# A change to a kernel

A Trainium2 kernel in Tile. Each change is traced through the code before it is run; then its result is given, and at the end why.

## The inputs

From the reference program:

~~~python
D_MODEL = 1024
BATCH = 1
SEQ = 1024
DEPTH = 1
HEAD_DIM = 64
HEADS_PER_GROUP = 8
DILATED_GROUPS = ((128, 1), (512, 4), (2048, 16))
N_GROUPS = len(DILATED_GROUPS)
N_ATTN_HEADS = N_GROUPS * HEADS_PER_GROUP
ATTN_W = N_ATTN_HEADS * HEAD_DIM
ATTN_OUT_W = HEADS_PER_GROUP * HEAD_DIM
BLOCK = 128
REL_BUCKETS = 32
REL_MAX_DISTANCE = 2048
CONV_CHANNELS = D_MODEL
CONV_WIDTH = 31
FFN_HIDDEN = -(-8 * D_MODEL // (3 * 256)) * 256
IN_W = 3 * ATTN_W + 2 * CONV_CHANNELS + 2 * D_MODEL
RMS_EPS = 1e-6
LN_EPS = 1e-5
NEG_INF = -1e30
kernel_name = "hybrid_dilated_attn_conformer_conv_gated_block"
_drawn_inputs = setup_inputs
def setup_inputs(seed: int = 0) -> dict:
    key = jax.random.key(seed)
    ks = jax.random.split(key, 20)
    f32 = jnp.float32
    def nrm(k, shape, scale):
        return jax.random.normal(k, shape, f32) * scale
    def gain(k, shape):
        return 1.0 + 0.05 * jax.random.normal(k, shape, f32)
    return {
        "x": jax.random.normal(ks[0], (BATCH, SEQ, D_MODEL), f32),
        "rel_bias_table": nrm(ks[1], (REL_BUCKETS, N_ATTN_HEADS), 0.2),
        "g_pre_mix": gain(ks[2], (DEPTH, D_MODEL)),
        "w_in": nrm(ks[3], (DEPTH, D_MODEL, IN_W), D_MODEL ** -0.5),
        "b_glu": nrm(ks[4], (DEPTH, 2 * CONV_CHANNELS), 0.02),
        "w_dw": nrm(ks[5], (DEPTH, CONV_WIDTH, CONV_CHANNELS), CONV_WIDTH ** -0.5),
        "b_dw": nrm(ks[6], (DEPTH, CONV_CHANNELS), 0.02),
        "g_conv_ln": gain(ks[7], (DEPTH, CONV_CHANNELS)),
        "b_conv_ln": nrm(ks[8], (DEPTH, CONV_CHANNELS), 0.02),
        "w_conv_out": nrm(ks[9], (DEPTH, CONV_CHANNELS, D_MODEL), CONV_CHANNELS ** -0.5),
        "b_conv_out": nrm(ks[10], (DEPTH, D_MODEL), 0.02),
        "w_attn_out": nrm(ks[11], (DEPTH, ATTN_OUT_W, D_MODEL), ATTN_OUT_W ** -0.5),
        "w_mix_out": nrm(ks[12], (DEPTH, D_MODEL, D_MODEL), D_MODEL ** -0.5),
        "g_post_mix": gain(ks[13], (DEPTH, D_MODEL)),
        "g_pre_ffn": gain(ks[14], (DEPTH, D_MODEL)),
        "w_ffn_in": nrm(ks[15], (DEPTH, D_MODEL, 2 * FFN_HIDDEN), D_MODEL ** -0.5),
        "w_ffn_out": nrm(ks[16], (DEPTH, FFN_HIDDEN, D_MODEL), FFN_HIDDEN ** -0.5),
        "g_post_ffn": gain(ks[17], (DEPTH, D_MODEL)),
    }
def setup_inputs(seed=0):
    import zlib
    import numpy as np
    out = dict(_drawn_inputs(seed))
    spreads = {}
    factors = {'b_glu': 3.046, 'b_conv_ln': 3.637}
    for name, (base, spread) in spreads.items():
        noise = np.random.default_rng([zlib.crc32(name.encode()), seed]).standard_normal(out[name].shape)
        drawn = base * np.exp(spread * noise) if base else spread * noise
        out[name] = __import__('jax').numpy.asarray(drawn.astype(out[name].dtype))
    for name, factor in factors.items():
        out[name] = (out[name] * factor).astype(out[name].dtype)
    return out
~~~

## The kernel

This version passes the check below. Parts that the changes do not touch are left out, as marked.

~~~python
from contextlib import ExitStack
from collections import deque
import math
import concourse.bass as bass
import concourse.tile as tile
from concourse import mybir
from concourse._compat import with_exitstack
F32 = mybir.dt.float32
# ... lines 9 to 14 stand in the diff
H = 512
FF = 2816
FT = FF // 128
TAPS = 31
DILS = (1, 4, 8)
SPAN = 128
NEG = -1e30
# ... lines 22 to 35 stand in the diff
NPAR = C_POSTF + 8
def f(ap):
    return ap.bitcast(F32)
class Build:
    def __init__(self, ctx, tc, aps):
        self.tc, self.nc = tc, tc.nc
        self.__dict__.update(aps)
        self.small = ctx.enter_context(tc.tile_pool(name="small", bufs=1))
        self.pool = ctx.enter_context(tc.tile_pool(name="big", bufs=1))
        self.pctx = None
        self.dram = ctx.enter_context(tc.tile_pool(name="dr", bufs=1, space=bass.MemoryType.DRAM))
        ctx.enter_context(tc.manual_schedule())
        self.uid = 0
        self.gens = []
        self.raw, self.hl, self.pieces, self.plan = {}, {}, deque(), {}
        self.jobs, self.sent, self.queued = [], 0, 0
        self.wsplit = self.nc.vector
    def slot(self, dt=F32, shape=None):
        self.uid += 1
        return self.pool.tile(shape or [128, 1024], dt, tag="b", bufs=NSLOT, name=f"b{self.uid}")
    def half(self, dt=F32):
        self.uid += 1
        return self.pool.tile([128, 512], dt, tag="c", bufs=NHALF, name=f"c{self.uid}")
    def banks(self, **tags):
# ... lines 60 to 63 left out
        self.psum = self.pctx.enter_context(self.tc.tile_pool(
            name=f"ps{self.uid}", bufs=1, space=bass.MemoryType.PSUM, reuse_waits="tile"))
        self.tags = tags
    def bank(self, tag="g"):
        self.uid += 1
        return self.psum.tile([128, 512], F32, tag=tag, bufs=self.tags[tag], name=f"p{self.uid}")
# ... lines 70 to 72 left out
    def bg(self, g):
        e = [g, 0]
        self.gens.append(e)
        return e
    ticks = 0
    def tick(self):
# ... lines 79 to 83 left out
        for e in list(self.gens):
# ... lines 85 to 89 left out
            except StopIteration:
                self.gens.remove(e)
    fine, RATE, credit = None, RV, 0
    def beat(self):
# ... lines 94 to 96 left out
        while self.credit >= 1 and self.fine is not None:
# ... lines 98 to 100 left out
    def finish(self, e):
        if e in self.gens:
            for _ in e[0]:
                pass
            self.gens.remove(e)
# ... lines 106 to 108 left out
    def flush(self, i):
        while any(p[0] <= i for p in self.pieces):
            self.one_piece()
    def load_ahead(self, i):
        while self.sent < min(len(self.jobs), i + 1):
            j = self.sent
            src, n, _ = self.jobs[j]
            self.raw[j] = self.slot()
            self.nc.sync.dma_start(self.raw[j][:, :n], src)
            self.sent += 1
    def part(self, i, c):
        nc = self.nc
        n = self.jobs[i][1]
        s = slice(c * n // 2, (c + 1) * n // 2)
        if c == 0:
            self.hl[i] = (self.slot(F32R), self.slot(F32R))
        hi, lo = self.hl[i]
        r = self.raw[i]
        nc.scalar.copy(hi[:, s], r[:, s])
        (nc.vector if c == 0 else self.wsplit).tensor_tensor(lo[:, s], r[:, s], f(hi[:, s]), op=OP.subtract)
        if c == 1:
            del self.raw[i]
    def both(self, x):
        hi, lo = self.slot(F32R), self.slot(F32R)
        self.nc.scalar.copy(hi, x)
        self.wsplit.tensor_tensor(lo, x, f(hi), op=OP.subtract)
        return hi, lo
    def quarters(self, i, c):
# ... lines 137 to 142 left out
        add = self.wsplit.tensor_tensor
        l, r = slice(0, H), slice(H, 2 * H)
# ... lines 145 to 147 left out
        elif c == 1:
# ... lines 149 to 151 left out
        elif c == 2:
            h, w = self.both(self.s12)
            o["S1"], o["S2"] = (h[:, l], w[:, l]), (h[:, r], w[:, r])
        elif c == 3:
# ... lines 156 to 159 left out
        elif c == 4:
# ... lines 161 to 163 left out
        else:
            x = self.slot(F32R)
            nc.scalar.copy(x[:, l], a22)
            add(x[:, r], a22, f(x[:, l]), op=OP.subtract)
            o["A22"] = (x[:, l], x[:, r])
            del self.raw[i], self.raw[i - 1], self.hl[i]
    def queue_split(self, i):
        while self.queued < min(self.sent, i + 1):
            j = self.queued
            if self.jobs[j][2] == "row2":
                for c in range(3):
                    self.pieces.append((j, lambda j=j, c=c: self.quarters(j, c)))
            elif self.jobs[j][2] != "row1":
                for c in range(2):
                    self.pieces.append((j, lambda j=j, c=c: self.part(j, c)))
            self.queued += 1
    ahead = 0
    def weights(self, i):
        J = self.jobs
        def after(j):
            j += 1
            while j + 1 < len(J) and J[j + 1][2] in ("second", "row2"):
                j += 1
            return j
        j = after(i - 1) if i == 0 or J[i][2] not in ("second", "row2") else i
        j = after(j)
        j += self.ahead
        self.load_ahead(after(j))
# ... lines 192 to 194 left out
    def timed(self, now, then, load, split):
# ... lines 196 to 198 left out
        self.plan.setdefault(self.ticks + load, []).append(lambda: self.load_ahead(then[-1]))
        self.plan.setdefault(self.ticks + split, []).append(lambda: self.queue_split(then[-1]))
        return [self.hl.pop(i) for i in now]
    def pair(self, i):
# ... lines 203 to 208 left out
        if n < len(J) and J[n][2] == "row1":
            todo += [(LD, lambda: self.load_ahead(n + 1))]
            todo += [(k, lambda c=c: self.quarters(n + 1, c)) for c, k in enumerate(PC)]
            self.queued = n + 2
        elif n < len(J):
            todo += [(5, lambda: self.load_ahead(n + 1)), (20, lambda: self.queue_split(n + 1))]
        for k, s in todo:
            self.plan.setdefault(t + k, []).append(s)
        return self.hl[i]
    def unit(self, w, rhs, nk):
        nc = self.nc
        ps = self.bank()
        hi, lo = w
        for kt in range(nk):
            a, b = rhs(kt)
            s = slice(kt * 128, (kt + 1) * 128)
            nc.tensor.matmul(ps, hi[:, s], a, start=kt == 0, stop=False)
            self.beat()
            nc.tensor.matmul(ps, hi[:, s], b, start=False, stop=False)
            self.beat()
            nc.tensor.matmul(ps, lo[:, s], a, start=False, stop=kt == nk - 1)
# ... lines 230 to 232 left out
    def prod(self, ps, w, rhs, first, last):
        nc = self.nc
        hi, lo = w
        for kt in range(4):
            a, b = rhs[kt]
            s = slice(kt * 128, (kt + 1) * 128)
            nc.tensor.matmul(ps, hi[:, s], a, start=first and kt == 0, stop=False, skip_group_check=True)
            nc.tensor.matmul(ps, hi[:, s], b, start=False, stop=False, skip_group_check=True)
            nc.tensor.matmul(ps, lo[:, s], a, start=False, stop=kt == 3, skip_group_check=True)
            self.tick()
    def winograd(self, W, T, f11, f12, f21, f22):
        nc = self.nc
        X, Z = self.bank(), self.bank()
        x1, x2, v1 = self.half(), self.half(), self.half()
        self.prod(X, W["A11"], T["B11"], True, False)
        nc.scalar.copy(x1, X)
        self.prod(Z, W["A12"], T["B21"], True, True)
        rest = f11(Z, x1)
        Z = x1 = None
        self.prod(X, W["S2"], T["T2"], False, False)
        nc.scalar.copy(x2, X)
        V = self.bank()
        if rest:
            rest()
        self.prod(V, W["S1"], T["T1"], True, False)
        nc.scalar.copy(v1, V)
        self.prod(X, W["S3"], T["T3"], False, False)
        rest = f22(X, v1)
        v1 = None
        self.prod(V, W["S4"], T["B22"], False, True)
        if rest:
            rest()
        rest = f12(V, x2)
        V = x2 = None
        self.prod(X, W["A22"], T["T4"], False, True)
        if rest:
            rest()
        f21(X)
    def quarter_sums(self, B, blocks):
        nc = self.nc
        T = {n: [] for n in ("T1", "T2", "T3", "T4")}
        def keep(name, x):
            x = self.split(x, H)
            T[name].append((x[:, :H], x[:, H:]))
        last = None
        for i in range(4):
# ... lines 279 to 282 left out
            if last is not None:
                keep("T4", last)
                last = None
# ... lines 286 to 291 left out
            last = t1
# ... lines 293 to 296 left out
        last = None
        T["B11"], T["B21"], T["B22"] = blocks
        self.T = T
    def rstd(self, acc, n, eps_col):
        nc = self.nc
        nt = n // 128
        ps = self.bank("s")
# ... lines 304 to 306 left out
        st = self.tiny(8, "st", 2)
# ... lines 308 to 323 left out
    def consts(self):
# ... lines 325 to 327 left out
        self.ident = self.small.tile([128, 128], F32, name="ident")
# ... lines 329 to 343 left out
    def bias_lines(self):
        nc = self.nc
        self.rep = []
        def load(g):
            oh = self.slot()
            nc.sync.dma_start(oh[0:33, :384], self.p_onehot[g])
            return oh
        nxt = load(0)
        yield 10
        for g in range(3):
            oh, nxt = nxt, load(g + 1) if g < 2 else None
# ... lines 355 to 367 left out
    def bias_tile(self, g, hp):
        nc = self.nc
        bt = self.half()
        rep = self.rep[g]
        base = rep.offset + 2 * hp * 128 * 384
        nc.sync.dma_start(bt.rearrange("p (h c) -> p h c", h=2),
                          bass.AP(tensor=rep.tensor, offset=base + 127,
                                  ap=[[383, 128], [128 * 384, 2], [1, 256]]))
        return bt
    def start(self, jobs):
# ... lines 378 to 384 left out
        for hf in range(2):
# ... lines 386 to 391 left out
        for kt in range(2, KT):
# ... lines 393 to 395 left out
        self.hH, self.hL, acc = [], [], None
        for kt in range(KT):
            hi, lo = self.slot(F32R), self.slot(F32R)
# ... lines 399 to 412 left out
            self.hH.append(hi)
            self.hL.append(lo)
        for i in jobs:
            del self.raw[i]
        self.load_ahead(jobs[-1] + 2)
        self.queue_split(jobs[-1] + 2)
        norm = self.rstd(acc, T, self.eps_rms)
        pb = None
        for kt in range(KT):
            s = slice(kt * 128, (kt + 1) * 128)
            for i in range(n):
                for a, b in ((W[i][0], self.hH), (W[i][0], self.hL), (W[i][1], self.hH)):
                    for hf in range(2):
                        nc.tensor.matmul(banks[i][hf], a[:, s], b[kt][:, hf * H:(hf + 1) * H],
                                         start=kt == 0 and a is W[i][0] and b is self.hH,
                                         stop=kt == KT - 1 and a is W[i][1])
                self.tick()
            if kt == KT - 3:
                next(norm)
            if kt == KT - 2:
# ... lines 433 to 437 left out
        for hf in range(2):
            nc.scalar.copy(self.rs[:, hf * H:(hf + 1) * H], pb[hf])
        self.xs = xs
        return banks
    def renorm(self):
        nc = self.nc
        nh, nl = [], []
        for kt in range(KT + 1):
            if kt < KT:
                nh.append(self.slot(F32R))
                x = self.xs[kt]
                nc.vector.scalar_tensor_tensor(x, x, self.col(C_PRE + kt), self.rs, op0=OP.mult, op1=OP.mult)
                nc.scalar.copy(nh[kt], x)
                yield 1
            if kt:
                nl.append(self.slot(F32R))
                nc.vector.tensor_tensor(nl[-1], self.xs[kt - 1], f(nh[kt - 1]), op=OP.subtract)
                yield 2
        self.new = nh, nl
    def h_rhs(self, hf):
        s = slice(hf * H, (hf + 1) * H)
        return lambda kt: (self.hH[kt][:, s], self.hL[kt][:, s])
    def gate_out(self, j, sg, hf, ps, raw):
        nc = self.nc
        s = sg[:, hf * H:(hf + 1) * H]
        if raw:
            nc.vector.tensor_tensor(s, ps, self.rs[:, hf * H:(hf + 1) * H], op=OP.mult)
            ps = s
        nc.scalar.activation(s, ps, AF.Sigmoid, bias=self.col(C_BG + j))
    def glu_out(self, j, sg, hf, ps, raw):
        nc = self.nc
        s = sg[:, hf * H:(hf + 1) * H]
        if raw:
            t = self.half()
            nc.vector.tensor_tensor(t, ps, self.rs[:, hf * H:(hf + 1) * H], op=OP.mult)
            ps = t
        nc.vector.scalar_tensor_tensor(s, ps, self.col(C_BU + j), s, op0=OP.add, op1=OP.mult)
    def gate(self, j, job, raw=False):
        w = self.weights(job)
        sg = self.slot()
        for hf in range(2):
            self.gate_out(j, sg, hf, self.unit(w, self.h_rhs(hf), KT), raw)
        return sg
    def glu(self, j, job, sg, raw=False):
        w = self.weights(job)
        for hf in range(2):
            self.glu_out(j, sg, hf, self.unit(w, self.h_rhs(hf), KT), raw)
# ... lines 485 to 487 left out
    def conv_consts(self):
# ... lines 489 to 493 left out
        nc.vector.tensor_scalar(self.bias2, self.par[:, C_BDW:C_BDW + 8], 2.0, None, op0=OP.mult)
    def conv(self):
# ... lines 496 to 501 left out
        nxt = fetch(0)
        yield 0
        for b in range(8):
            while self.un <= b:
                yield 0
            u = nxt
# ... lines 508 to 510 left out
            nxt = None
            x = u.rearrange("p (m e) -> p e m", e=2)
            s = self.half()
            nc.vector.tensor_tensor(s, x[:, 0], x[:, 1], op=OP.add)
            src = (x[:, 0], x[:, 1], s)
            A = [self.bank("cv") for _ in range(3)]
            for j in range(16):
                if j == 8 and b < 7 and self.un > b + 1:
                    nxt = fetch(b + 1)
                w = (self.lag(b, 2 * j), self.lag(b, 2 * j + 1) if j < 15 else None,
                     self.pairs[:, b, j:j + 1] if j < 15 else self.lag(b, 30))
                for i in range(3):
                    if w[i] is None:
                        continue
                    if j == 0 and i == 1:
                        nc.vector.tensor_scalar(A[i], src[i], w[i], None, op0=OP.mult)
                    elif j == 0:
                        nc.vector.tensor_scalar(A[i], src[i], w[i], self.col(C_BDW + b) if i == 0 else
                                                self.bias2[:, b:b + 1], op0=OP.mult, op1=OP.add)
                    else:
                        nc.vector.scalar_tensor_tensor(A[i][:, j:], src[i][:, :H - j], w[i], A[i][:, j:],
                                                       op0=OP.mult, op1=OP.add)
                    yield self.conv_gap
            u = x = src = None
            o = self.slot()
            nc.scalar.copy(s, A[0])
            nc.scalar.copy(o[:, 0:1], A[0][:, 0:1])
# ... lines 538 to 540 left out
            nc.vector.tensor_tensor(o[:, H:], A[2], s, op=OP.subtract)
# ... lines 542 to 554 left out
    def half_out(self, dst, hf, x):
        self.nc.sync.dma_start(dst[:, hf * H:(hf + 1) * H], x)
    def glu_pair(self, j, job):
# ... lines 558 to 568 left out
        def f12(z, x):
            nc.vector.tensor_tensor(x, z, x, op=OP.add)
            def rest():
                sigmoid(x)
                nc.vector.scalar_tensor_tensor(x, s[1], -1.0, x, op0=OP.mult, op1=OP.mult)
# ... lines 574 to 576 left out
        def f21(x):
            u = self.half()
            nc.scalar.activation(u, x, AF.Identity, scale=-1.0, bias=self.col(C_BU + j))
            nc.vector.tensor_tensor(u, u, s[0], op=OP.mult)
            self.half_out(self.d_u[j], 0, u)
            self.un = j + 1
        self.winograd(self.pair(job), self.T, f11, f12, f21, f22)
    def gate_pair(self, dst, job):
        nc = self.nc
        def row1(hf):
            def g(z, x):
                nc.vector.tensor_tensor(x, z, x, op=OP.add)
                def rest():
                    nc.scalar.activation(x, x, AF.Sigmoid)
                    self.half_out(dst[0], hf, x)
                return rest
            return g
        def f22(x, v):
            nc.vector.tensor_tensor(v, x, v, op=OP.add)
            def rest():
                nc.scalar.activation(v, v, AF.Sigmoid, scale=-1.0)
                self.half_out(dst[1], 1, v)
            return rest
        def f21(x):
            o = self.half()
            nc.scalar.activation(o, x, AF.Sigmoid, scale=-1.0)
            self.half_out(dst[1], 0, o)
        self.winograd(self.pair(job), self.T, row1(0), row1(1), f21, f22)
    def qk_pair(self, g, hp, job):
        nc = self.nc
        dil = DILS[g]
        kh, kl, qh, ql = self.d_qk[g, hp]
        def perm(t):
            return t if dil == 1 else t.rearrange("p (c m) -> p m c", c=dil)
        def nat(t):
            return t if dil == 1 else t.rearrange("p (m c) -> p m c", c=dil)
        def out(dst, hf, t):
            if dil == 1:
                self.half_out(dst, hf, t)
            else:
                nc.sync.dma_start(dst.rearrange("p (c h m) -> p c h m", c=dil, h=2)[:, :, hf],
                                  t.rearrange("p (c m) -> p c m", c=dil))
        def parts(y, hf, dh, dl, scale):
            h = self.half(F32R)
            if scale is None:
                nc.scalar.copy(h, y)
                nc.vector.tensor_tensor(y.bitcast(F32R), y, f(h), op=OP.subtract)
            else:
                nc.scalar.activation(h, y, AF.Copy, scale=scale)
                nc.vector.scalar_tensor_tensor(y.bitcast(F32R), y, scale, f(h), op0=OP.mult, op1=OP.subtract)
            out(dh, hf, f(h))
            out(dl, hf, y)
        def row1(hf):
            def g(z, x):
                y = self.half()
                nc.vector.tensor_tensor(perm(y), nat(z), nat(x), op=OP.add)
                return lambda: parts(y, hf, kh, kl, None)
            return g
        def f22(x, v):
            y = self.half()
            nc.vector.tensor_tensor(perm(y), nat(x), nat(v), op=OP.add)
            return lambda: parts(y, 1, qh, ql, -0.125)
        def f21(x):
            h, l = self.half(F32R), self.half(F32R)
            nc.scalar.activation(perm(h), nat(x), AF.Copy, scale=-0.125)
            nc.vector.scalar_tensor_tensor(perm(l), nat(x), -0.125, perm(f(h)), op0=OP.mult, op1=OP.subtract)
            out(qh, 0, f(h))
            out(ql, 0, f(l))
        self.winograd(self.pair(job), self.T, row1(0), row1(1), f21, f22)
    def stacks(self, g, hp):
        nc = self.nc
        kh, kl, qh, ql = self.d_qk[g, hp]
        Q, K = [], []
        for hh in range(2):
            r = slice(hh * 64, hh * 64 + 64)
            k, l, q = self.slot(F32R), self.slot(F32R), self.slot(F32R)
            for h, (x, y) in enumerate(((qh, q), (ql, q), (kh, k), (kh, k), (kl, l), (kl, l))):
                nc.sync.dma_start(f(y[64 * (h % 2):64 * (h % 2) + 64]), x[r])
            Q.append(q)
# ... lines 656 to 693 stand in the diff
        order = [(g, hp) for g in range(3) for hp in range(4)]
        nxt, cur, u = self.stacks(*order.pop(0)), None, 8
# ... lines 696 to 717 stand in the diff
    def att_s(self, a, p, V, u):
        nc = self.nc
        g, hp, Q, K, bt, _ = p
        if g == 0:
            blocks = [u - 1, u] if u else [u]
        elif g == 1:
            blocks = [u - 1, u] if u % 2 else [u]
        else:
            blocks = [u]
        w0 = min(blocks[0], 6) if len(blocks) == 2 else (u // 2) * 2
# ... lines 728 to 738 stand in the diff
        st = p[5][:, u, :]
        nm = self.tiny(2, "nm", 4)
        for hh in range(2):
            nc.vector.tensor_tensor_reduce(sp[:, hh * 256:hh * 256 + n], ps[:, hh * 256 + d:hh * 256 + d + n],
                                           bt[:, hh * 256 + 256 - n:(hh + 1) * 256], 1.0, -3e38, OP.add, OP.max,
                                           st[:, hh:hh + 1])
        nc.vector.tensor_scalar(nm, st[:, 0:2], -1.0, None, op0=OP.mult)
        a.update(g=g, hp=hp, u=u, blocks=blocks, sp=sp, V=V, nm=nm, st=p[5], n=n)
    def att_e(self, a):
        nc = self.nc
        sp, n, u = a["sp"], a["n"], a["u"]
        for hh in range(2):
            nc.scalar.activation(sp[:, hh * 256:hh * 256 + n], sp[:, hh * 256:hh * 256 + n], AF.Exp,
                                 bias=a["nm"][:, hh:hh + 1], accum_out=a["st"][:, u, 2 + hh:3 + hh])
        if u == 7:
            self.tokens_out(a["g"], self.d_st[a["g"]][:, a["hp"], :], a["st"])
    def tokens_out(self, g, dst, src):
        if g == 0:
            d = dst.rearrange("(u p) e -> p u e", p=128)
            self.nc.sync.dma_start(d, src)
        elif g == 1:
            d = dst.rearrange("(b p c) e -> b p c e", b=2, c=4)
            for b in range(2):
                self.nc.sync.dma_start(d[b], src[:, b::2, :])
        else:
            d = dst.rearrange("(p u) e -> p u e", u=8)
            self.nc.sync.dma_start(d, src)
    def att_t(self, a):
        nc = self.nc
        nb = len(a["blocks"])
        ps = self.bank("t")
        for hh in range(2):
            for kb in range(nb):
# ... lines 772 to 804 stand in the diff
        sw = self.slot()
        st = sw[:, :384].rearrange("p (g t h e) -> p g t h e", g=3, t=8, h=4)
# ... lines 807 to 829 stand in the diff
        sc = self.slot()
        def v(i):
            return sc[:, i * 64:(i + 1) * 64].rearrange("p (t h e) -> p t h e", t=8, h=4)
        w = sc[:, 512:704].rearrange("p (t g h e) -> p g t h e", t=8, g=3, h=4)
        nc.vector.tensor_tensor(v(0), st[:, 0, :, :, 0:2], st[:, 1, :, :, 0:2], op=OP.max)
        nc.vector.tensor_tensor(v(0), v(0), st[:, 2, :, :, 0:2], op=OP.max)
        for g in range(3):
            nc.vector.tensor_tensor(v(1 + g), st[:, g, :, :, 0:2], v(0), op=OP.subtract)
        nc.scalar.activation(sc[:, 64:256], sc[:, 64:256], AF.Exp)
        yield 2
        for g in range(3):
            nc.vector.tensor_tensor(v(4 + g), st[:, g, :, :, 2:4], v(1 + g), op=OP.mult)
        nc.vector.tensor_tensor(v(4), v(4), v(5), op=OP.add)
        nc.vector.tensor_tensor(v(4), v(4), v(6), op=OP.add)
# ... lines 844 to 881 stand in the diff
        nc.scalar.copy(s[:, :n], src)
        nc.vector.tensor_tensor(s[:, 512:512 + n], src, f(s[:, :n]), op=OP.subtract)
        return s
    def rhs(self, ops):
        return lambda kt: (ops[kt][:, :512], ops[kt][:, 512:])
    def conv_norm(self):
        nc = self.nc
        ones = self.tiny(128, "ones", 1)
        nc.vector.memset(ones, 1.0 / D)
        mean = self.slot()
        A = []
        def load():
            A.append(self.slot())
            nc.sync.dma_start(A[-1], self.d_conv[len(A) - 1])
        for _ in range(4):
            load()
        yield 3
        for hf in range(2):
            s = slice(hf * H, (hf + 1) * H)
            ps = self.bank("s")
            nc.tensor.matmul(ps, ones, self.csum[:, s], start=True, stop=True)
            nc.scalar.copy(mean[:, s], ps)
# ... lines 904 to 906 left out
        for b in range(10):
            if b < 4:
                load()
            if b < 8:
                nc.vector.tensor_tensor(A[b], A[b], mean, op=OP.subtract)
            if 0 < b < 9:
                q.append(self.slot())
# ... lines 914 to 921 left out
        pb = yield from self.rstd(q[0], T, self.eps_ln)
        rs = self.slot()
        for hf in range(2):
            nc.scalar.copy(rs[:, hf * H:(hf + 1) * H], pb[hf])
        q = None
        for b in range(9):
            if b < 8:
                nc.vector.tensor_tensor(A[b], A[b], rs, op=OP.mult)
# ... lines 930 to 936 left out
    def conv_split(self):
        self.cop = [[], []]
        nc = self.nc
        def load(i):
            hf, b = divmod(i, 8)
            x = self.half()
            nc.sync.dma_start(x, self.d_act[b][:, hf * H:(hf + 1) * H])
            return x
        x = [load(i) for i in range(5)]
        yield 8
        for i in range(16):
            self.cop[i // 8].append(self.split(x.pop(0), H))
            if i < 11:
                x.append(load(i + 5))
            yield 1
            while i == 7 and self.hH is not None:
                yield 0
    def rstd_rows(self, m, e):
# ... lines 955 to 960 left out
        nc.vector.scalar_tensor_tensor(t, r, r, a, op0=OP.mult, op1=OP.mult)
        nc.vector.tensor_scalar(t, t, -0.5, 1.5, op0=OP.mult, op1=OP.add)
        nc.vector.tensor_tensor(r, r, t, op=OP.mult)
        return r
    def residual(self, banks, x, gain, out, gap=0):
# ... lines 966 to 973 left out
        for nh in range(2):
            s = slice(nh * H, (nh + 1) * H)
            nc.vector.scalar_tensor_tensor(out[:, s], banks[nh], r, gain[:, s], op0=OP.mult, op1=OP.mult)
            yield gap
        for nh in range(2):
            s = slice(nh * H, (nh + 1) * H)
            nc.vector.tensor_tensor(out[:, s], out[:, s], x[nh], op=OP.add)
            yield gap
    def mix_norm(self, tt, banks, x):
        nc = self.nc
        x2 = self.slot()
        yield from self.residual(banks, x, self.g_mix, x2)
# ... lines 986 to 992 left out
        self.hn[tt // 4].append(hn)
        if tt % 4 == 3:
            yield 12
            op, y = [], None
            for kt in range(8):
                ps = self.bank("s")
                for i in range(4):
                    nc.tensor.transpose(ps[:, i * 128:(i + 1) * 128], self.hn[tt // 4][i][:, kt * 128:(kt + 1) * 128], self.ident)
                if y is not None:
                    op.append(self.split(y, H))
# ... lines 1003 to 1006 left out
                self.h2f[tt // 4].append(y)
                yield 1
            op.append(self.split(y, H))
            self.h2[tt // 4] = op
            self.hn[tt // 4] = None
    def row_gain(self, src):
        g = self.slot()
        self.nc.sync.dma_start(g, bass.AP(tensor=src.tensor, offset=src.offset, ap=[[0, 128], [1, D]]))
        return g
def build(ctx, tc, aps):
    B = Build(ctx, tc, aps)
# ... lines 1018 to 1020 left out
    def job(src, n=1024, kind=""):
        J.append((src, n, kind))
# ... lines 1023 to 1027 left out
        return job(w_in[b], kind="row2")
    glu_jobs = [(job(w_in[NG + j]), job(w_in[NU + j])) for j in range(FIRST)]
    glu_pairs = [pair(NG + j, NU + j) for j in range(FIRST, 8)]
    ga = [pair(NGA + n, NGA + n + 1) for n in range(0, 8, 2)]
    gc = [pair(NGC + n, NGC + n + 1) for n in range(0, 8 - LATE, 2)]
    qkj = {(g, hp): pair(NK + 4 * g + hp, NQ + 4 * g + hp) for g in range(3) for hp in range(4)}
    vj = {(g, hg): (job(aps["w_v"][2 * g + hg, 0]), job(aps["w_v"][2 * g + hg, 1], kind="second"))
          for g in range(3) for hg in range(2)}
    late = [job(w_in[NGC + n]) for n in range(8 - LATE, 8)]
    co = [job(aps["w_co"][n]) for n in range(8)]
    ao = [job(aps["w_ao"][n], 512) for n in range(8)]
    mx = [job(aps["w_mx"][j]) for j in range(8)]
    fi = [(job(aps["w_fi"][j], kind="row1" if j >= PLAIN else ""),
           job(aps["w_fi"][FT + j], kind="row2" if j >= PLAIN else "")) for j in range(FT)]
    B.d_conv = [B.dram.tile([128, 1024], F32, name=f"dconv{b}") for b in range(8)]
    B.d_ga = [B.dram.tile([128, 1024], F32, name=f"dga{b}") for b in range(8)]
    B.d_act = [B.dram.tile([128, 1024], F32, name=f"dact{b}") for b in range(8)]
    B.d_u = [B.dram.tile([128, 1024], F32, name=f"du{b}") for b in range(8)]
    B.d_qk = {(g, hp): [B.dram.tile([128, 1024], F32, name=f"d{n}{g}{hp}") for n in ("kh", "kl", "qh", "ql")]
              for g in range(3) for hp in range(4)}
    B.d_gc = [B.dram.tile([128, 1024], F32, name=f"dgc{b}") for b in range(8)]
# ... lines 1049 to 1061 stand in the diff
    sgs = [B.slot(), B.slot()]
    for hf in range(2):
        B.gate_out(0, sgs[0], hf, banks[0][hf], True)
    for hf in range(2):
        B.glu_out(0, sgs[0], hf, banks[1][hf], True)
    u_out(0, sgs[0])
    for hf in range(2):
        B.gate_out(1, sgs[1], hf, banks[2][hf], True)
    banks = None
    B.banks(g=5, cv=3)
    rn = B.bg(B.renorm())
    bl = B.bg(B.bias_lines())
    u_out(1, B.glu(1, glu_jobs[1][1], sgs[1], True))
    sgs = None
    u_out(2, B.glu(2, glu_jobs[2][1], B.gate(2, glu_jobs[2][0], True), True))
    B.finish(rn)
    B.hH, B.hL = B.new
    xs = [[x[:, hf * H:(hf + 1) * H] for x in B.xs] for hf in range(2)]
    B.new = B.xs = B.rs = None
    h = [[(x[:, hf * H:(hf + 1) * H], y[:, hf * H:(hf + 1) * H]) for x, y in zip(B.hH, B.hL)] for hf in range(2)]
    qs = B.bg(B.quarter_sums(xs, (h[0][:4], h[0][4:], h[1][4:])))
    h = xs = None
    B.wsplit = nc.gpsimd
# ... lines 1085 to 1091 left out
    B.PIECE = 4
# ... lines 1093 to 1098 left out
    for g in range(3):
        for hp in range(4):
            B.qk_pair(g, hp, qkj[g, hp])
    B.T = None
    B.wsplit = nc.vector
    B.PIECE = 6
    B.finish(conv)
    assert bl not in B.gens
    B.banks(g=2, s=2, t=2, o=2)
    cn = B.bg(B.conv_norm())
    att = B.attention(cn)
    vs = list(vj.values()) + [late[:1] or co[:1]]
    for i, (g, hg) in enumerate(vj):
        if i == 1:
            next(att)
        B.v(g, hg, vs[i], vs[i + 1])
        if i == 1:
            B.fine = att
    assert cn not in B.gens
    cs = B.bg(B.conv_split())
    B.RATE = RU
    B.PIECE = 3
    for n in range(LATE):
        w = B.weights(late[n])
        s = B.slot()
        for hf in range(2):
            nc.scalar.copy(s[:, hf * H:(hf + 1) * H], B.unit(w, B.h_rhs(hf), KT))
        nc.sync.dma_start(B.d_gc[8 - LATE + n], s)
    w = s = None
    B.hH = B.hL = None
    B.OT = {}
    merge = None
    while len(B.cop[0]) < 8:
# ... lines 1132 to 1137 left out
    nxt = gate_load(B.d_gc[0])
    ws = {}
    for n, hf in [(0, 0), (1, 0), (0, 1), (1, 1)] + [(n, hf) for n in range(2, 8) for hf in range(2)]:
        if hf == 0:
            ws[n] = B.weights(co[n])
            mg.append(nxt)
            nxt = gate_load(B.d_gc[n + 1] if n < 7 else B.d_ga[0])
        while hf == 1 and len(B.cop[1]) < 8:
# ... lines 1146 to 1149 left out
        ps = B.unit(ws[n], B.rhs(B.cop[hf]), KT)
# ... lines 1151 to 1153 left out
        nc.vector.scalar_tensor_tensor(c, ps, B.col(C_BCO + n), c, op0=OP.add, op1=OP.mult)
        if hf:
            del ws[n]
    B.finish(cs)
    B.cop = None
# ... lines 1159 to 1162 left out
    B.PIECE = 1
    B.wsplit = nc.gpsimd
    for n in range(8):
        B.ahead = int(n >= 5)
        w = B.weights(ao[n])
        c, nxt = nxt, gate_load(B.d_ga[n + 1]) if n < 7 else None
        for hf in range(2):
            ps = B.unit(w, B.rhs(B.OT[hf]), 4)
            s = slice(hf * H, (hf + 1) * H)
            nc.vector.tensor_tensor(c[:, s], ps, c[:, s], op=OP.mult)
            nc.vector.tensor_tensor(c[:, s], c[:, s], mg[n][:, s], op=OP.add)
            x = B.slot(F32R)
            nc.scalar.copy(x[:, :H], c[:, s])
            mop[hf][n] = x
            rest()
            rest = lambda x=x, c=c[:, s]: nc.vector.tensor_tensor(x[:, H:], c, f(x[:, :H]), op=OP.subtract)
        mg[n] = None
    rest()
    B.OT = None
    W = [B.weights(mx[0])]
    B.g_mix = B.row_gain(aps["g_mix_row"])
    B.hn, B.h2, B.h2f = [[], []], [None, None], [[], []]
    norms = []
    def load_x(tt):
        x = (B.half(), B.half())
# ... lines 1188 to 1190 left out
    B.PIECE = 2
    xt = {0: load_x(0), 1: load_x(1)}
    for tiles in ((0, 1), (2,), (3,), (4,), (5,), (6,), (7,)):
        banks = {tt: (B.bank(), B.bank()) for tt in tiles}
        for kt in range(KT):
            if len(W) == kt:
                W.append(B.weights(mx[kt]))
            for tt in tiles:
                m = mop[tt // 4]
                o = (tt % 4) * 128
                for st, wt, a, b in ((m[kt][:, o:o + 128], W[kt][0], 1, 0), (m[kt][:, o:o + 128], W[kt][1], 0, 0),
                                     (m[kt][:, H + o:H + o + 128], W[kt][0], 0, 1)):
                    for nh in range(2):
                        nc.tensor.matmul(banks[tt][nh], st, wt[:, nh * H:(nh + 1) * H], start=bool(kt == 0 and a),
                                         stop=bool(kt == KT - 1 and b))
# ... lines 1206 to 1209 left out
        B.PIECE = 3
        B.ahead = 0
        m = None
        for tt in tiles:
# ... lines 1214 to 1219 left out
            norms.append(B.bg(B.mix_norm(tt, banks[tt], xt.pop(tt))))
    for e in norms[:-1]:
        B.finish(e)
    B.PIECE = 4
    held = {}
    def spill(p, name, x):
        nc.sync.dma_start(B.d_q[name][p], x)
    def sums(p, a11, a12, a21, a22):
        sub = nc.vector.tensor_tensor
        if a12 is None and a22 is None:
            s3 = B.half()
            sub(s3, a11, a21, op=OP.subtract)
            spill(p, "A11", a11)
            spill(p, "S3", s3)
        elif a12 is None:
# ... lines 1235 to 1237 left out
            sub(a11, a21, a11, op=OP.subtract)
            spill(p, "S2", a11)
        else:
            spill(p, "A12", a12)
            s4 = B.half()
            sub(s4, a12, a11, op=OP.subtract)
            spill(p, "S4", s4)
    def ffn_half(j, hf, W):
        o = B.half()
        ps = B.unit(W[0], B.rhs(B.h2[hf]), KT)
        nc.scalar.activation(o, ps, AF.Silu)
        ps = B.unit(W[1], B.rhs(B.h2[hf]), KT)
        nc.vector.tensor_tensor(o, ps, o, op=OP.mult)
        held[j, hf] = o
    B.wsplit = nc.vector
    Ws = []
    for j in range(PLAIN):
        Ws.append((B.weights(fi[j][0]), B.weights(fi[j][1])))
        ffn_half(j, 0, Ws[j])
    B.finish(norms[-1])
    B.g_mix = None
    h2 = [[(x[:, :H], x[:, H:]) for x in y] for y in B.h2]
    B.wsplit = nc.gpsimd
# ... lines 1261 to 1266 left out
    B.h2 = B.h2f = None
# ... lines 1268 to 1276 left out
    Wo, al, ws, T2, T3 = {}, {}, {}, {}, {}
    L, R = slice(0, H), slice(H, T)
    def w_load(p, r, c):
        if (p, r) not in Wo:
            Wo[p, r] = B.slot()
        s = (L, R)[c]
        nc.sync.dma_start(Wo[p, r][:, s], wo[2 * p + r][:, s])
    def a_load(k):
        if k < 7 * NP:
            x = B.half()
# ... lines 1287 to 1289 left out
    def loads(k):
# ... lines 1291 to 1293 left out
        while extra and (22 - len(extra)) * 30 <= 22 * (k - LEAD + 1):
            w_load(*extra.pop(0))
    def t2(p):
        if p // 2 not in T2:
            T2[p // 2] = B.slot()
        return T2[p // 2][:, (L, R)[p % 2]]
# ... lines 1300 to 1310 left out
        ws[k] = B.split(x, H)
# ... lines 1312 to 1367 left out
    B.T = None
    gain = B.row_gain(aps["g_ffn_row"])
    B.banks(g=8)
# ... lines 1371 to 1374 left out
        nc.scalar.activation(q, src, AF.Square, scale=ROOT, accum_out=SS[h][t][:, c:c + 1])
    def out_norm(h, t, last, gap):
        c, src = last
# ... lines 1378 to 1419 left out
    X, Y = [B.bank() for _ in range(4)], None
    for i in range(7):
        if i == 1 or i == 3:
            Y = [B.bank() for _ in range(4)]
# ... lines 1424 to 1468 left out
    while any(e in B.gens for e in bg):
# ... lines 1470 to 1479 left out
def kernel(**inputs):
# ... lines 1481 to 1493 left out
    dw = g["w_dw"][0][::-1].reshape(TAPS, 8, 128).transpose(2, 1, 0).reshape(128, 8 * TAPS)
# ... lines 1495 to 1501 left out
    for i, dil in enumerate(DILS):
# ... lines 1503 to 1533 left out
~~~

## The check

Each version is built for the chip and then run in the instruction-level simulator with its race detector on. The run must end, and the outputs must be finite and agree with the reference within bounds. A version can fail by a data race, a semaphore race, a deadlock, NaN or inf, wrong values, a read of memory that it has not written, or a refusal by the build. The simulator fills memory that was never written with NaN and refuses most reads of bytes that still belong to an earlier tile. Tile gives a tile its slot at its first write; tiles of one tag take their slots in the order in which the code first writes them, while other ready work may be reordered; a deadlock over slots is found when the kernel is built. The race detector takes semaphore waits and drains, with what follows from them, as order. Queue order serves between TensorE's matmuls and transposes, except in the row-tile case below; on another engine it does not order a compute instruction's write after an earlier compute instruction's read, whatever the distance. It also counts as data races, when nothing orders them, two engines on one PSUM bank and 32-partition quadrant, reads included; two matmuls from different row tiles of one tiling mode into one bank and quadrant; and two Pool instructions in which different Q7 cores both read or both write the same 16 partitions, the cores being counted from each operand's start partition. A wait on an engine's compute instruction covers its earlier compute instructions. Most reads of SBUF or PSUM bytes last written under another tensor's name are refused, padding included.

## Change 1, to the kernel above

~~~diff
--- before.py
+++ after.py
@@ -9,6 +9,7 @@
 F32R = mybir.dt.float32r
 AF = mybir.ActivationFunctionType
 OP = mybir.AluOpType
+AX = mybir.AxisListType
 T = 1024
 D = 1024
 KT = 8
@@ -22,14 +23,14 @@
 RMS_EPS = 1e-6
 ROOT = 1 / 32
 LN_EPS = 1e-5
-RV, RU = 1.2, 1.5
+RV, RU = 0.51, 0.98
 LD, PC = 7, (18, 20, 26)
 FIRST = 4
 LATE = 2
 PLAIN = 2
 LAST = 5
 NSLOT = 45
-NHALF = 10
+NHALF = 11
 C_PRE, C_BU, C_BG, C_DW, C_BDW = 0, 8, 16, 24, 24 + 8 * TAPS
 C_GLN = C_BDW + 8
 C_BLN, C_BCO, C_POST, C_PREF, C_POSTF = (C_GLN + 8 * (i + 1) for i in range(5))
@@ -656,38 +657,49 @@
             K.append((k, l))
         return (g, hp, Q, K, self.bias_tile(g, hp),
                 self.tiny(32, "stat", 3).rearrange("p (u e) -> p u e", u=8))
+    def values(self, g, hp):
+        V = []
+        src = self.d_v[g, hp // 2][:, (hp % 2) * 256:(hp % 2 + 1) * 256]
+        for i in range(2):
+            v = self.slot(F32R)
+            d = f(v).rearrange("p (u e) -> p u e", u=4)
+            if g == 0:
+                self.nc.sync.dma_start(d, src.rearrange("(u p) e -> p u e", p=128)[:, i * 4:i * 4 + 4])
+            elif g == 1:
+                for b in range(2):
+                    self.nc.sync.dma_start(d[:, b::2, :], src.rearrange("(b p c) e -> b p c e", b=2, c=4)[b][:, 2 * i:2 * i + 2])
+            else:
+                self.nc.sync.dma_start(d, src.rearrange("(p u) e -> p u e", u=8)[:, i * 4:i * 4 + 4])
+            V.append(v)
+        return V
     def v(self, g, hg, now, then):
         nc = self.nc
-        dil = DILS[g]
         W = self.timed(now, then, 6, 12)
-        out = (self.slot(), self.slot())
+        dst = self.d_v[g, hg].rearrange("(t p) e -> p t e", p=128)
         for i in range(0, 8, 2):
             ps = self.bank()
             for e in range(2):
+                t = slice((i + e) * 128, (i + e + 1) * 128)
+                o = ps[:, e * 256:(e + 1) * 256]
                 for kt in range(KT):
                     hi, lo = W[kt // 4]
                     s = slice((kt % 4) * 256, (kt % 4 + 1) * 256)
-                    st = []
-                    for a in (self.hH[kt], self.hL[kt]):
-                        if g == 0:
-                            st.append(a[:, (i + e) * 128:(i + e + 1) * 128])
-                        elif g == 1:
-                            c, b = divmod(i + e, 2)
-                            o = c + b * 512
-                            st.append(a[:, o:o + 4 * 127 + 1:4])
-                        else:
-                            st.append(a[:, i + e:i + e + 8 * 127 + 1:8])
-                    o = ps[:, e * 256:(e + 1) * 256]
-                    nc.tensor.matmul(o, st[0], hi[:, s], start=kt == 0, stop=False)
+                    a, b = self.hH[kt][:, t], self.hL[kt][:, t]
+                    nc.tensor.matmul(o, a, hi[:, s], start=kt == 0, stop=False)
                     self.beat()
-                    nc.tensor.matmul(o, st[0], lo[:, s], start=False, stop=False)
+                    nc.tensor.matmul(o, a, lo[:, s], start=False, stop=False)
                     self.beat()
-                    nc.tensor.matmul(o, st[1], hi[:, s], start=False, stop=kt == KT - 1)
+                    nc.tensor.matmul(o, b, hi[:, s], start=False, stop=kt == KT - 1)
                     self.beat()
                     if kt % 2:
                         self.tick()
-            nc.scalar.copy(out[i // 4][:, (i % 4) * 256:(i % 4 + 2) * 256], ps)
-        self.V[g, hg] = out
+            x = self.slot(F32R)
+            v = x.rearrange("p (t e c) -> p t e c", t=8, e=2)
+            y = ps.rearrange("p (t c) -> p t c", t=8)
+            nc.scalar.copy(v[:, :, 0], y)
+            nc.vector.tensor_tensor(v[:, :, 1], y, f(v[:, :, 0]), op=OP.subtract)
+            nc.sync.dma_start(dst[:, i:i + 2], f(x).rearrange("p (t e) -> p t e", t=2))
+        self.vn += 1
     LT, LP = 3, 4
     def attention(self, after):
         live, s, total = {}, 0, 96
@@ -696,22 +708,23 @@
         while s < total + self.LP:
             if s < total:
                 if u == 8:
-                    while (nxt[0], nxt[1] // 2) not in self.V or after in self.gens:
+                    while nxt[0] * 2 + nxt[1] // 2 >= self.vn or after in self.gens:
                         yield 0
-                    V = self.V[nxt[0], nxt[1] // 2]
-                    if nxt[1] % 2:
-                        del self.V[nxt[0], nxt[1] // 2]
+                    V = self.values(nxt[0], nxt[1])
                     cur, u, nxt = nxt, 0, None
                 live[s] = a = {}
                 yield from self.att_s(a, cur, V, u)
                 u += 1
-                if u == 3 and order:
+                if u == 8:
+                    cur = V = None
+                if u == 4 and order:
                     nxt = self.stacks(*order.pop(0))
             if 0 <= s - 1 < total:
                 self.att_e(live[s - 1])
             yield 0
             if 0 <= s - self.LT < total:
-                yield from self.att_t(live[s - self.LT])
+                self.att_t(live[s - self.LT])
+                yield 0
             if 0 <= s - self.LP < total:
                 yield from self.att_p(live.pop(s - self.LP))
             s += 1
@@ -728,11 +741,10 @@
         d = (blocks[0] - w0) * 128
         n = 128 * len(blocks)
         ps = self.bank("s")
+        q, k = slice(u * 128, (u + 1) * 128), slice(w0 * 128, w0 * 128 + 256)
         for hh in range(2):
-            q, k = slice(u * 128, (u + 1) * 128), slice(w0 * 128, w0 * 128 + 256)
-            o = ps[:, hh * 256:(hh + 1) * 256]
             for i in range(2):
-                nc.tensor.matmul(o, Q[hh][:, q], K[hh][i][:, k], start=i == 0, stop=i == 1)
+                nc.tensor.matmul(ps[:, hh * 256:(hh + 1) * 256], Q[hh][:, q], K[hh][i][:, k], start=i == 0, stop=i == 1)
                 if hh + i < 2:
                     yield 0
         sp = self.half()
@@ -772,33 +784,34 @@
                 i = hh * nb + kb
                 nc.tensor.transpose(ps[:, i * 128:(i + 1) * 128],
                                     a["sp"][:, hh * 256 + kb * 128:hh * 256 + (kb + 1) * 128], self.ident)
-                yield 0
-        pt = self.half()
-        nc.scalar.copy(pt[:, :2 * nb * 128], ps[:, :2 * nb * 128])
-        a["pt"] = pt
+        a["sp"] = None
+        n = 2 * nb * 128
+        hi, lo = self.half(F32R), self.half(F32R)
+        nc.scalar.copy(hi[:, :n], ps[:, :n])
+        nc.vector.tensor_tensor(lo[:, :n], ps[:, :n], f(hi[:, :n]), op=OP.subtract)
+        a["pt"] = hi, lo
     def att_p(self, a):
         nc = self.nc
         g, hp, u, nb = a["g"], a["hp"], a["u"], len(a["blocks"])
         ps = self.bank("o")
-        for i, kb in enumerate(a["blocks"]):
-            for hh in range(2):
-                c = (kb % 4) * 256 + (hp % 2) * 128 + hh * 64
-                nc.tensor.matmul(ps[hh * 64:(hh + 1) * 64, 0:128], a["V"][kb // 4][:, c:c + 64],
-                                 a["pt"][:, (hh * nb + i) * 128:(hh * nb + i + 1) * 128],
-                                 start=i == 0, stop=i == nb - 1, skip_group_check=True)
+        hi, lo = a["pt"]
+        for hh in range(2):
+            o = hh * 128
+            for i, kb in enumerate(a["blocks"]):
+                c = (kb % 4) * 256 + hh * 128
+                v = a["V"][kb // 4]
+                s = slice((hh * nb + i) * 128, (hh * nb + i + 1) * 128)
+                nc.tensor.matmul(ps[:, o:o + 128], hi[:, s], v[:, c:c + 128], start=i == 0, stop=False,
+                                 skip_group_check=True)
+                nc.tensor.matmul(ps[:, o:o + 64], lo[:, s], v[:, c:c + 64], start=False, stop=i == nb - 1,
+                                 skip_group_check=True)
                 yield 0
         if u == 0:
             self.O = self.slot()
-        if g == 0:
-            d = self.O[:, u * 128:(u + 1) * 128]
-        elif g == 1:
-            c, b = divmod(u, 2)
-            d = self.O[:, c + b * 512:c + b * 512 + 4 * 127 + 1:4]
-        else:
-            d = self.O[:, u:u + 8 * 127 + 1:8]
-        nc.vector.tensor_copy(d, ps[:, 0:128])
+        nc.vector.tensor_reduce(self.O[:, u * 128:(u + 1) * 128].rearrange("p (h c) -> p h c", h=2),
+                                ps[:, :256].rearrange("p (h e c) -> p h c e", h=2, e=2), AX.X, OP.add)
         if u == 7:
-            nc.sync.dma_start(self.d_att[g, hp], self.O)
+            self.tokens_out(g, self.d_att[g][:, hp * 128:(hp + 1) * 128], self.O.rearrange("p (u e) -> p u e", u=8))
             self.O = None
     def merge(self):
         nc = self.nc
@@ -807,23 +820,11 @@
         for g in range(3):
             for tt in range(8):
                 nc.sync.dma_start(st[:, g, tt], self.d_st[g][tt * 128:(tt + 1) * 128])
-        def load(i):
-            hp, hf = divmod(i, 2)
+        def load(t):
             r = []
             for g in range(3):
-                t = self.half()
-                nc.sync.dma_start(t, self.d_att[g, hp][:, hf * H:(hf + 1) * H])
-                r.append(t)
-            return r
-        def spread(hp):
-            r = []
-            for g in range(3):
-                t = self.slot()
-                for hh in range(2):
-                    nc.sync.dma_start(t[hh * 64:(hh + 1) * 64], bass.AP(
-                        tensor=self.d_w.tensor, offset=self.d_w.offset + (g * 8 + hp * 2 + hh) * T,
-                        ap=[[0, 64], [1, T]]))
-                r.append(t)
+                r.append(self.half())
+                nc.sync.dma_start(r[g], self.d_att[g][t * 128:(t + 1) * 128, :])
             return r
         nxt = load(0)
         yield 20
@@ -844,38 +845,32 @@
         nc.vector.reciprocal(v(5), v(4))
         for g in range(3):
             nc.vector.tensor_tensor(w[:, g], v(1 + g), v(5), op=OP.mult)
-        yield 8
+        sw = None
+        yield 2
+        self.OT = {0: [], 1: []}
         for hf in range(2):
-            ps = self.bank("s")
+            m = []
             for i in range(4):
                 t = hf * 4 + i
-                nc.tensor.transpose(ps[0:24, i * 128:(i + 1) * 128], sc[:, 512 + t * 24:536 + t * 24], self.ident)
-            nc.scalar.copy(sw[0:24, hf * H:(hf + 1) * H], ps[0:24])
-        nc.sync.dma_start(self.d_w, sw[0:24])
-        sc = sw = None
-        ws = spread(0)
-        yield 8
-        self.OT = {0: [], 1: []}
-        last = None
-        for i in range(8):
-            hp, hf = divmod(i, 2)
-            r = nxt
-            if i < 7:
-                nxt = load(i + 1)
-            for g in range(3):
-                nc.vector.tensor_tensor(r[g], r[g], ws[g][:, hf * H:(hf + 1) * H], op=OP.mult)
+                r = nxt
+                nxt = load(t + 1) if t < 7 else None
+                for g in range(3):
+                    a = sc[:, 512 + t * 24 + g * 8:512 + t * 24 + g * 8 + 8].unsqueeze(2).to_broadcast([128, 8, 64])
+                    y = r[g].rearrange("p (h c) -> p h c", h=8)
+                    nc.vector.tensor_tensor(y, y, a, op=OP.mult)
+                    if g:
+                        nc.vector.tensor_tensor(r[0], r[0], r[g], op=OP.add)
+                        r[g] = None
+                    yield 1
+                m.append(r[0])
+                r = y = None
+            for hp in range(4):
+                ps = self.bank("s")
+                for i in range(4):
+                    nc.tensor.transpose(ps[:, i * 128:(i + 1) * 128], m[i][:, hp * 128:(hp + 1) * 128], self.ident)
+                self.OT[hf].append(self.split(ps, H))
                 yield 1
-            if last:
-                self.OT[last[0]].append(self.split(last[1], H))
-                yield 1
-            if hf and hp < 3:
-                ws = spread(hp + 1)
-            nc.vector.tensor_tensor(r[0], r[0], r[1], op=OP.add)
-            yield 0
-            nc.vector.tensor_tensor(r[0], r[0], r[2], op=OP.add)
-            last = hf, r[0]
-            yield 1
-        self.OT[1].append(self.split(r[0], H))
+            m = None
     def split(self, src, n):
         nc = self.nc
         s = self.slot(F32R)
@@ -1049,13 +1044,13 @@
     B.d_x2 = [B.dram.tile([128, 1024], F32, name=f"dx2{t}") for t in range(8)]
     B.d_q = {n: [B.dram.tile([128, H], F32, name=f"dq{n}_{p}") for p in range(FT // 2)]
              for n in ("A11", "A12", "A22", "S1", "S2", "S3", "S4")}
-    B.d_att = {(g, hp): B.dram.tile([128, T], F32, name=f"datt{g}{hp}") for g in range(3) for hp in range(4)}
-    B.d_w = B.dram.tile([24, T], F32, name="dw")
+    B.d_att = [B.dram.tile([T, H], F32, name=f"datt{g}") for g in range(3)]
+    B.d_v = {(g, hg): B.dram.tile([T, 512], F32, name=f"dv{g}{hg}") for g in range(3) for hg in range(2)}
     B.d_st = [B.dram.tile([1024, 4, 4], F32, name=f"dst{g}") for g in range(3)]
     def u_out(j, x):
         nc.sync.dma_start(B.d_u[j], x)
         B.un = j + 1
-    B.V, B.un = {}, 0
+    B.vn, B.un = 0, 0
     j0 = (glu_jobs[0][0], glu_jobs[0][1], glu_jobs[1][0])
     B.banks(g=6, s=2)
     banks = B.start(j0)
~~~

### Trace

1. Hunks in order.
   - `AX` is added.
   - `RV, RU` fall from 1.2, 1.5 to 0.51, 0.98. `NHALF` goes 10 to 11 (tag "c").
   - New `values` loads two F32R slots per (g, hp) from `d_v`.
   - `v` multiplies tokens in natural order, splits into hi/lo, writes `d_v`, counts `self.vn`.
   - `attention` gates on `vn`, drops `cur`/`V` at u == 8 and loads stacks at u == 4.
   - `att_s` is a rewrite of slices.
   - `att_t` makes two F32R halves. `att_p` puts queries on partitions, in bank "o", and reduces.
   - `merge` weights token-major tiles and transposes them in bank "s".
   - `d_att` becomes three [1024, 512] tiles; `d_v` replaces `d_w`.

2. Space. Tag "b" takes 45 × 4096 = 184320 B, tag "c" 11 × 2048 = 22528 B, together 206848. The limit is about 208 KiB, about 212,800, leaving about 5,950 for the small pool. Its printed parts are parameters 328 × 4 = 1312, ident 512, pair taps 8 × 15 × 4 = 480, bias2 32, ones 512, stat 3 × 128 = 384, nm 4 × 32 = 128 (slots are padded to 32), st 2 × 32 = 64. The sum is 3424 B, or 210272 in all, with about 2,500 to spare. Other tiny tiles stand in left-out lines, so this holds for the printed part only.

3. `v`. For i = 0, `ps` has tile 0 in columns 0:256 and tile 1 in 256:512. Each e finishes its chain before the other's `start`, so clearing the bank's bits costs nothing. `y` is [128, 8, 64]; `v[:, :, 0]` and `v[:, :, 1]` are [128, 8, 64] with stride 128. Hence `x` holds, per tile, four heads of 64 hi then 64 lo, 512 columns, matching `t=2`. At i = 6, `dst[:, 6:8]` covers rows 768 to 1023. Every byte of `d_v` is written. The subtract has one PSUM input and one SBUF input, so the one-PSUM-input rule for VectorE holds.

4. Does `values` give the keys in the order of K? For g = 0, block u is rows 128u + p. For g = 1 the old code took c, b = divmod(u, 2), token c + 512b + 4p. The view "(b p c)" has token 512b + 4p + c; for i = 1, b = 1 it reads c = 2, 3 into local slots 1, 3, that is u = 5, 7, whose divmod gives c = 2, 3 and b = 1. For g = 2, "(p u)" is 8p + u, as before. The order matches, and both slots are filled completely.

5. Columns. hp = 3 reads 256:512 of hg = 1, heads 2 and 3 of that half. `c = (kb % 4) * 256 + hh * 128` picks hi|lo of head hh. The old offset was (hp%2)·128 + hh·64 in 64-wide heads: the same head.

6. Gate. (0,0) needs `0 >= vn` false, so vn ≥ 1; (2,2) gives 2·2 + 1 = 5, so vn = 6. `vn` rises only after the last DMA into that `d_v`, so the write precedes the read in code and Tile orders the DRAM access. `u == 8` sets `cur` to None, but the next trip runs `cur, u, nxt = nxt, 0, None`, and `nxt` was made at u == 4. On the last pair `s` reaches 96 and no `att_s` follows. Closed.

7. `att_t`. Transposes fill 2·nb·128 ≤ 512 columns. ScalarE writes hi, VectorE reads the same bank and hi; the dependence on hi orders them, so the two engines are not on the bank together. The yield is gone from the body and the caller no longer uses `yield from`; consistent.

8. `att_p`, nb = 2. hh = 0: start over 0:128, then lo·Vhi adds on 0:64, block 1 adds on both. hh = 1 starts at 128:256; this clears the bits of 0:128, as the Trainium skill (PSUM) says `first_mm` clears bits over the whole bank × quadrants but not data. Does any hh = 0 matmul come afterwards? No: hh is the outer loop, so that group is complete. Columns 64:128 get hi·Vlo. All of 0:256 is written.

9. The reduce. View "(h e c) -> p h c e" is [128, 2, 64, 2]; summing e gives hi·Vhi + lo·Vhi + hi·Vlo. Output `O[:, u*128:...]` is [128, 2, 64]. PSUM input, fp32 SBUF output, free axis: legal on VectorE. The positional order `AX.X, OP.add` cannot be confirmed from any printed line; this stays a small risk of a build refusal.

10. `tokens_out` with e = 128: g = 1 has `d[b]` [128, 4, 128] against `src[:, b::2, :]` [128, 4, 128]. Each hp fills 128 columns and all eight u fill 1024 rows, so `d_att[g]` is fully written before `merge` reads it, provided `merge` starts after attention; the start stands in left-out lines.

11. `merge`. Weights lie at 512 + 24t + 8g + 2h + e. The slice of 8 is the head index 2hp + hh, and `y` has h = 8 heads at 64 columns in that same order. The statistics are token-major by the same `tokens_out`, so partition p of tile t is token 128t + p. Transposing gives [128 channels, 128 tokens]; four make 512 tokens, and OT[hf][hp] receives `split(ps, H)`. Four entries per half serve the nk = 4 units. `sc` stays referenced; only `sw` is dropped, after its last read.

12. Halves in `merge`: at t = 3, `m` has 3, r 3, nxt 3, which is 9 ≤ 11. At t = 4 the old `m` tiles are freed by transposes that need no "c" slot. Closed.

13. Halves in attention beside `conv_split`, which holds 5 at its `i == 7` wait. By plain code order, att_t(s−3) leaves sp 3, hi/lo 4, bias tiles 2: 9, plus 5 is 14 > 11. Is this a deadlock? The blocked writers are ScalarE (hi) and VectorE (lo). TensorE is not blocked: it runs att_p(s−4), freeing one pair, then QK(s+1), then the transposes of s−2, freeing that sp; banks "s", "t", "o" have two each. Held then are sp(s), sp(s−1), two bias tiles, hi, lo: 6 + 5 = 11. It fits exactly. The same count before gave one half fewer, 10, equal to the old constant.

14. "b" slots. With the low rates attention makes about 760 yields, its waits at the gate apart: 768 beats of `v` give 392, the late units 94, so at least 270 fall beside the `co` units (384 beats, 376 yields). Midway: cop 16, mg 4, stacks 12, values 2, O 1, gates 2, weights about 6: 43 of 45. During the late units: hH/hL 16, cop 8, stacks 12, values 2, O 1, output 1, weights about 6: 46, a code-order peak with the same cross-engine relief. The exact timing stands in left-out lines, so neither a cycle nor its absence is proved.

15. Weighing. Layout, PSUM bits, DRAM coverage and head order all close. The riskiest new access is the pair of halves in `att_t`, closed by `NHALF = 11` at exactly 11. Left are a slot deadlock in tags "c" or "b", then a refusal of the reduce's arguments. Neither is shown by a printed line, so the forecast is a pass.

Verdict before the run: it passes the check (chance of passing: 73 in 100).

### Result

The version passed the check.

## Why change 1 passed

A near version deadlocked:

~~~text
DeadlockException: Deadlock detected!
Tile c1194_7685 (needed by I-7687, InstTensorTensor from kernel.py::797) is waiting for a slot of tag 'c' of pool 'big' (bufs=10); all of that tag's slots are held by c1091_7175, c1163_7567, c1175_7624, c1181_7645, c1182_7647, c1183_7649, c1184_7651, c1185_7653, c1190_7673, c1193_7684.
If the tiles on a line above must be live at the same time, raise bufs= for their tag or give some of them another tag.
  line 1531, in kernel: with tile.TileContext(nc) as tc:
~~~

From that version to this one:

~~~diff
--- before.py
+++ after.py
@@ -31,5 +31,5 @@
 LAST = 5
 NSLOT = 45
-NHALF = 10
+NHALF = 11
 C_PRE, C_BU, C_BG, C_DW, C_BDW = 0, 8, 16, 24, 24 + 8 * TAPS
 C_GLN = C_BDW + 8
@@ -651,14 +651,10 @@
         for hh in range(2):
             r = slice(hh * 64, hh * 64 + 64)
-            k, q = self.slot(F32R), self.slot(F32R)
-            for h in range(2):
-                d = slice(64 * h, 64 * h + 64)
-                nc.sync.dma_start(f(q[d]), (qh if h == hh else ql)[r])
-                nc.sync.dma_start(f(k[d]), kh[r])
+            k, l, q = self.slot(F32R), self.slot(F32R), self.slot(F32R)
+            for h, (x, y) in enumerate(((qh, q), (ql, q), (kh, k), (kh, k), (kl, l), (kl, l))):
+                nc.sync.dma_start(f(y[64 * (h % 2):64 * (h % 2) + 64]), x[r])
             Q.append(q)
-            K.append(k)
-        L = self.slot(F32R)
-        nc.sync.dma_start(f(L), kl)
-        return (g, hp, Q, (K, L), self.bias_tile(g, hp),
+            K.append((k, l))
+        return (g, hp, Q, K, self.bias_tile(g, hp),
                 self.tiny(32, "stat", 3).rearrange("p (u e) -> p u e", u=8))
     def values(self, g, hp):
@@ -735,5 +731,5 @@
     def att_s(self, a, p, V, u):
         nc = self.nc
-        g, hp, Q, (K, L), bt, _ = p
+        g, hp, Q, K, bt, _ = p
         if g == 0:
             blocks = [u - 1, u] if u else [u]
@@ -747,9 +743,7 @@
         ps = self.bank("s")
         q, k = slice(u * 128, (u + 1) * 128), slice(w0 * 128, w0 * 128 + 256)
-        for i in range(2):
-            for hh in range(2):
-                r = slice(hh * 64, hh * 64 + 64) if i else slice(0, 128)
-                nc.tensor.matmul(ps[:, hh * 256:(hh + 1) * 256], Q[hh][r, q], (L if i else K[hh])[r, k],
-                                 start=i == 0, stop=i == 1, skip_group_check=True)
+        for hh in range(2):
+            for i in range(2):
+                nc.tensor.matmul(ps[:, hh * 256:(hh + 1) * 256], Q[hh][:, q], K[hh][i][:, k], start=i == 0, stop=i == 1)
                 if hh + i < 2:
                     yield 0
~~~

The tightest place is `hi, lo = self.half(F32R), self.half(F32R)` in `att_t`, running while `conv_split` keeps five halves. The deciding rule, from the message, is that a tile first written when every slot of its tag is held must wait. If no holder's release can come before that write, the build finds a deadlock.

In the near version an `InstTensorTensor` needs `c1194_7685`, one name after holder `c1193_7684`. That fits `lo` after `hi`. The ten holders likely are:
- two bias tiles (`c1091_7175`, `c1163_7567`);
- two score tiles (`c1175_7624`, `c1190_7673`);
- the five consecutive loads of `x = [load(i) for i in range(5)]` (`c1181_7645` to `c1185_7653`);
- `hi`.

That is 2 + 2 + 5 + 1 = 10, equal to `bufs=10`, so `lo` is the eleventh.

`hi` cannot be released before `lo` exists, since `att_p` uses both. The `conv_split` loads are released only by its splits, whose subtract is probably queued on VectorE behind the blocked one. `NHALF = 11` supplies the missing slot. Before the change `att_t` made only one half, `pt`, so ten sufficed. A run changing that constant alone was not run.

On a chip. No chip run of this version is shown, and a pass in the simulator leaves that open.

The trace in hindsight. The forecast was right. Step 13 decided it: two score tiles, two bias tiles, `hi`, `lo` and five `conv_split` halves make 11, and the near version's ten holders plus the waiting `lo` give the same total. It placed the peak at the `i == 7` wait. The message's consecutive names point to the first five loads, where the count is also five. The pass settles the argument order doubted in step 9 and the possible cycle on "b" slots in step 14, and on "c" slots in step 13. Steps 2, 10 and 14 leaned on left-out lines.

To carry over. When a change splits one staged tile into a hi/lo pair in a shared tag, count the tiles still held when the second of the pair is first written, including those of a background generator. The tag needs one slot more than the number of those whose release cannot come before that write.
